# Tensor-engine instruction order between the dense trunk and the expert loop: router logits, filler matmuls, waits, count load and token transposes

A Trainium2 kernel in raw Bass, reviewed for correctness before it was run.

## The reference

~~~python
import jax
import jax.numpy as jnp
from jax import lax
import numpy as np
D_MODEL = 1024
BATCH = 1
SEQ = 256
DEPTH = 2
N_META = 16
LEAD = 128
PAD = LEAD - N_META
Q_BLOCK = 128
CHUNK = 64
EPS = 1e-6
NEG_INF = -1e30
MLA_HEADS = 8
MLA_Q_LORA = 256
MLA_KV_LORA = 128
MLA_NOPE = 64
MLA_ROPE = 32
MLA_V = 64
MLA_QK = MLA_NOPE + MLA_ROPE
MLA_VW = MLA_HEADS * MLA_V
ROPE_THETA = 10000.0
GLA_HEADS = 4
GLA_DK = 64
GLA_DV = 128
GLA_KW = GLA_HEADS * GLA_DK
GLA_VW = GLA_HEADS * GLA_DV
GLA_GATE_RANK = 16
GLA_GATE_NORM = 16.0
HGRN_HEADS = 4
HGRN_DK = 128
HGRN_DV = 128
HGRN_KW = HGRN_HEADS * HGRN_DK
HGRN_VW = HGRN_HEADS * HGRN_DV
N_BRANCH = 3
IN_SPLITS = (MLA_Q_LORA, MLA_KV_LORA, MLA_ROPE, GLA_KW, GLA_KW, GLA_VW, GLA_GATE_RANK, GLA_VW, HGRN_KW, HGRN_KW, HGRN_VW, HGRN_VW, N_BRANCH * D_MODEL)
IN_COLS = sum(IN_SPLITS)
D_FF = 2816
N_EXPERTS = 8
TOP_K = 2
D_EXPERT = 3584
MOE_BLOCK = 128
N_DENSE = (DEPTH + 1) // 2
N_MOE = DEPTH // 2
kernel_name = 'hybrid_mla_gla_hgrn2_moe_block'
def rmsnorm(x, g):
    xf = x.astype(jnp.float32)
    y = xf * lax.rsqrt(jnp.mean(xf * xf, axis=-1, keepdims=True) + EPS)
    return (y * g.astype(jnp.float32)).astype(x.dtype)
def rope(x, pos):
    half = x.shape[-1] // 2
    inv = ROPE_THETA ** (-jnp.arange(half, dtype=jnp.float32) / half)
    ang = pos.astype(jnp.float32)[:, None] * inv[None, :]
    cos = jnp.cos(ang)[None, :, None, :]
    sin = jnp.sin(ang)[None, :, None, :]
    xf = x.astype(jnp.float32)
    x1, x2 = xf[..., :half], xf[..., half:]
    return jnp.concatenate([x1 * cos - x2 * sin, x1 * sin + x2 * cos], axis=-1).astype(x.dtype)
def causal_block_attention(q, k, v):
    B, L, H, dq = q.shape
    padw = ((0, 0), (PAD, 0), (0, 0), (0, 0))
    qp, kp, vp = (jnp.pad(t, padw) for t in (q, k, v))
    Lp = L + PAD
    nb = Lp // Q_BLOCK
    key_pos = jnp.arange(Lp)
    key_ok = key_pos >= PAD
    q_blocks = qp.reshape(B, nb, Q_BLOCK, H, dq).transpose(1, 0, 2, 3, 4)
    scale = dq ** -0.5
    def attend(args):
        qb, i = args
        s = jnp.einsum('bqhd,bkhd->bhqk', qb, kp).astype(jnp.float32) * scale
        q_pos = i * Q_BLOCK + jnp.arange(Q_BLOCK)
        mask = (key_pos[None, :] <= q_pos[:, None]) & key_ok[None, :]
        p = jax.nn.softmax(jnp.where(mask, s, NEG_INF), axis=-1).astype(vp.dtype)
        return jnp.einsum('bhqk,bkhd->bqhd', p, vp)
    o = lax.map(attend, (q_blocks, jnp.arange(nb)))
    o = o.transpose(1, 0, 2, 3, 4).reshape(B, Lp, H, v.shape[-1])
    return o[:, PAD:]
def chunk_gated_linear_attention(q, k, v, log_g):
    dtype = v.dtype
    B, L, H, dk = q.shape
    dv = v.shape[-1]
    Lp = L + PAD
    N = Lp // CHUNK
    padw = ((0, 0), (PAD, 0), (0, 0), (0, 0))
    def to_chunks(t):
        return jnp.pad(t.astype(jnp.float32), padw).reshape(B, N, CHUNK, H, t.shape[-1])
    q, k, v, log_g = (to_chunks(t) for t in (q, k, v, log_g))
    b = jnp.cumsum(log_g, axis=2)
    b_ref = b[:, :, CHUNK // 2 - 1:CHUNK // 2]
    b_last = b[:, :, CHUNK - 1:CHUNK]
    causal = jnp.tril(jnp.ones((CHUNK, CHUNK), dtype=bool))
    a = jnp.einsum('bnihd,bnjhd->bnhij', q * jnp.exp(b - b_ref), k * jnp.exp(b_ref - b))
    a = jnp.where(causal, a, 0.0)
    o_intra = jnp.einsum('bnhij,bnjhv->bnihv', a, v)
    d_state = jnp.einsum('bnjhd,bnjhv->bnhdv', k * jnp.exp(b_last - b), v)
    decay = jnp.exp(b_last[:, :, 0])
    def step(S, inp):
        ds_n, dec_n = inp
        return dec_n[..., None] * S + ds_n, S
    _, s_prev = lax.scan(step, jnp.zeros((B, H, dk, dv), jnp.float32),
                         (jnp.moveaxis(d_state, 1, 0), jnp.moveaxis(decay, 1, 0)))
    s_prev = jnp.moveaxis(s_prev, 0, 1)
    o_inter = jnp.einsum('bnihd,bnhdv->bnihv', q * jnp.exp(b), s_prev)
    o = (o_intra + o_inter).reshape(B, Lp, H, dv)[:, PAD:]
    return o.astype(dtype)
def mla_branch(x_dq, x_dkv, x_kr, cq_norm, w_uq, ckv_norm, w_ukv, q_norm, k_norm):
    B, L, _ = x_dq.shape
    pos = jnp.arange(L, dtype=jnp.int32)
    q = (rmsnorm(x_dq, cq_norm) @ w_uq).reshape(B, L, MLA_HEADS, MLA_QK)
    kv = (rmsnorm(x_dkv, ckv_norm) @ w_ukv).reshape(B, L, MLA_HEADS, MLA_NOPE + MLA_V)
    k_rope = jnp.broadcast_to(x_kr[:, :, None, :], (B, L, MLA_HEADS, MLA_ROPE))
    k = jnp.concatenate([kv[..., :MLA_NOPE], k_rope], axis=-1)
    v = kv[..., MLA_NOPE:]
    q = rmsnorm(q, q_norm)
    k = rmsnorm(k, k_norm)
    q = jnp.concatenate([q[..., :MLA_NOPE], rope(q[..., MLA_NOPE:], pos)], axis=-1)
    k = jnp.concatenate([k[..., :MLA_NOPE], rope(k[..., MLA_NOPE:], pos)], axis=-1)
    return causal_block_attention(q, k, v).reshape(B, L, MLA_VW)
def gla_branch(x_q, x_k, x_v, x_gd, x_r, w_g2, b_g, o_norm):
    B, L, _ = x_q.shape
    log_g = jax.nn.log_sigmoid((x_gd @ w_g2 + b_g).astype(jnp.float32)) / GLA_GATE_NORM
    q = x_q.reshape(B, L, GLA_HEADS, GLA_DK) * (GLA_DK ** -0.5)
    k = x_k.reshape(B, L, GLA_HEADS, GLA_DK)
    v = x_v.reshape(B, L, GLA_HEADS, GLA_DV)
    o = chunk_gated_linear_attention(q, k, v, log_g.reshape(B, L, GLA_HEADS, GLA_DK))
    return rmsnorm(o, o_norm).reshape(B, L, GLA_VW) * jax.nn.silu(x_r)
def hgrn2_branch(x_q, x_f, x_i, x_g, lower_bound, o_norm):
    B, L, _ = x_q.shape
    f = lower_bound + (1.0 - lower_bound) * jax.nn.sigmoid(x_f.astype(jnp.float32))
    log_f = jnp.log(f)
    k = 1.0 - f
    q = jax.nn.silu(x_q)
    o = chunk_gated_linear_attention(q.reshape(B, L, HGRN_HEADS, HGRN_DK), k.reshape(B, L, HGRN_HEADS, HGRN_DK),
                                     x_i.reshape(B, L, HGRN_HEADS, HGRN_DV), log_f.reshape(B, L, HGRN_HEADS, HGRN_DK))
    return rmsnorm(o, o_norm).reshape(B, L, HGRN_VW) * jax.nn.silu(x_g)
def swiglu(u, w_gate, w_up, w_down):
    return (jax.nn.silu(u @ w_gate) * (u @ w_up)) @ w_down
def moe_swiglu(u, w_router, b_router, w_gate, w_up, w_down):
    B, L, D = u.shape
    T = B * L
    A = T * TOP_K
    xt = u.reshape(T, D)
    logits = (xt @ w_router + b_router).astype(jnp.float32)
    top_val, top_idx = lax.top_k(logits, TOP_K)
    gate = jax.nn.softmax(top_val, axis=-1)
    e_flat = top_idx.reshape(A)
    tok_flat = jnp.repeat(jnp.arange(T, dtype=jnp.int32), TOP_K)
    order = jnp.argsort(e_flat)
    e_sorted = e_flat[order]
    counts = jnp.bincount(e_flat, length=N_EXPERTS)
    start = jnp.cumsum(counts) - counts
    padded = (counts + MOE_BLOCK - 1) // MOE_BLOCK * MOE_BLOCK
    pend = jnp.cumsum(padded)
    pstart = pend - padded
    dest = pstart[e_sorted] + jnp.arange(A) - start[e_sorted]
    n_blocks = -(-A // MOE_BLOCK) + N_EXPERTS
    P = n_blocks * MOE_BLOCK
    slot_tok = jnp.zeros((P,), jnp.int32).at[dest].set(tok_flat[order])
    slot_w = jnp.zeros((P,), jnp.float32).at[dest].set(gate.reshape(A)[order])
    block_expert = jnp.minimum(jnp.searchsorted(pend, jnp.arange(n_blocks) * MOE_BLOCK, side='right'), N_EXPERTS - 1)
    def expert_block(args):
        tok, e = args
        xb = xt[tok]
        hb = jax.nn.silu(xb @ w_gate[e]) * (xb @ w_up[e])
        return hb @ w_down[e]
    y_slots = lax.map(expert_block, (slot_tok.reshape(n_blocks, MOE_BLOCK), block_expert))
    y_slots = y_slots.reshape(P, D) * slot_w[:, None].astype(u.dtype)
    return jnp.zeros((T, D), u.dtype).at[slot_tok].add(y_slots).reshape(B, L, D)
def setup_inputs(seed: int = 0) -> dict:
    key = jax.random.key(seed)
    keys = iter(jax.random.split(key, 40))
    f32 = jnp.float32
    def w(shape, fan_in):
        return jax.random.normal(next(keys), shape, f32) * (fan_in ** -0.5)
    def gain(shape):
        return 1.0 + 0.02 * jax.random.normal(next(keys), shape, f32)
    def small(shape, s):
        return s * jax.random.normal(next(keys), shape, f32)
    return {
        'x': jax.random.normal(next(keys), (BATCH, SEQ, D_MODEL), f32),
        'meta_tokens': small((N_META, D_MODEL), 1.0),
        'attn_norm': gain((DEPTH, D_MODEL)),
        'w_in': w((DEPTH, D_MODEL, IN_COLS), D_MODEL),
        'mla_cq_norm': gain((DEPTH, MLA_Q_LORA)),
        'w_mla_uq': w((DEPTH, MLA_Q_LORA, MLA_HEADS * MLA_QK), MLA_Q_LORA),
        'mla_ckv_norm': gain((DEPTH, MLA_KV_LORA)),
        'w_mla_ukv': w((DEPTH, MLA_KV_LORA, MLA_HEADS * (MLA_NOPE + MLA_V)), MLA_KV_LORA),
        'mla_q_norm': gain((DEPTH, MLA_QK)),
        'mla_k_norm': gain((DEPTH, MLA_QK)),
        'w_gla_g2': w((DEPTH, GLA_GATE_RANK, GLA_KW), GLA_GATE_RANK),
        'b_gla_g': small((DEPTH, GLA_KW), 0.1),
        'gla_o_norm': gain((DEPTH, GLA_DV)),
        'hgrn_lower_bounds': small((DEPTH, HGRN_KW), 0.1),
        'hgrn_o_norm': gain((DEPTH, HGRN_DV)),
        'w_mla_o': w((DEPTH, MLA_VW, D_MODEL), MLA_VW),
        'w_gla_o': w((DEPTH, GLA_VW, D_MODEL), GLA_VW),
        'w_hgrn_o': w((DEPTH, HGRN_VW, D_MODEL), HGRN_VW),
        'w_out': w((DEPTH, D_MODEL, D_MODEL), D_MODEL),
        'ffn_norm': gain((DEPTH, D_MODEL)),
        'w_ff_gate': w((N_DENSE, D_MODEL, D_FF), D_MODEL),
        'w_ff_up': w((N_DENSE, D_MODEL, D_FF), D_MODEL),
        'w_ff_down': w((N_DENSE, D_FF, D_MODEL), D_FF),
        'w_router': w((N_MOE, D_MODEL, N_EXPERTS), D_MODEL),
        'b_router': small((N_MOE, N_EXPERTS), 0.01),
        'w_exp_gate': w((N_MOE, N_EXPERTS, D_MODEL, D_EXPERT), D_MODEL),
        'w_exp_up': w((N_MOE, N_EXPERTS, D_MODEL, D_EXPERT), D_MODEL),
        'w_exp_down': w((N_MOE, N_EXPERTS, D_EXPERT, D_MODEL), D_EXPERT),
    }
def reference(x, meta_tokens, attn_norm, w_in, mla_cq_norm, w_mla_uq, mla_ckv_norm, w_mla_ukv, mla_q_norm, mla_k_norm,
              w_gla_g2, b_gla_g, gla_o_norm, hgrn_lower_bounds, hgrn_o_norm, w_mla_o, w_gla_o, w_hgrn_o, w_out,
              ffn_norm, w_ff_gate, w_ff_up, w_ff_down, w_router, b_router, w_exp_gate, w_exp_up, w_exp_down):
    B = x.shape[0]
    meta = jnp.broadcast_to(meta_tokens[None].astype(x.dtype), (B, N_META, D_MODEL))
    h = jnp.concatenate([meta, x], axis=1)
    L = h.shape[1]
    lbs = jax.nn.softmax(hgrn_lower_bounds.astype(jnp.float32), axis=0)
    lbs = jnp.cumsum(lbs, axis=0) - lbs[0]
    offsets = np.cumsum(IN_SPLITS)[:-1]
    for layer in range(DEPTH):
        u = rmsnorm(h, attn_norm[layer])
        (mla_dq, mla_dkv, mla_kr, gla_q, gla_k, gla_v, gla_gd, gla_r,
         hgrn_q, hgrn_f, hgrn_i, hgrn_g, gate_logits) = jnp.split(u @ w_in[layer], offsets, axis=-1)
        o_mla = mla_branch(mla_dq, mla_dkv, mla_kr, mla_cq_norm[layer], w_mla_uq[layer], mla_ckv_norm[layer],
                           w_mla_ukv[layer], mla_q_norm[layer], mla_k_norm[layer])
        o_gla = gla_branch(gla_q, gla_k, gla_v, gla_gd, gla_r, w_gla_g2[layer], b_gla_g[layer], gla_o_norm[layer])
        o_hgrn = hgrn2_branch(hgrn_q, hgrn_f, hgrn_i, hgrn_g, lbs[layer], hgrn_o_norm[layer])
        gates = jax.nn.sigmoid(gate_logits).reshape(B, L, N_BRANCH, D_MODEL)
        mixed = (gates[:, :, 0] * (o_mla @ w_mla_o[layer])
                 + gates[:, :, 1] * (o_gla @ w_gla_o[layer])
                 + gates[:, :, 2] * (o_hgrn @ w_hgrn_o[layer]))
        h = h + mixed @ w_out[layer]
        u = rmsnorm(h, ffn_norm[layer])
        if layer % 2 == 0:
            i = layer // 2
            h = h + swiglu(u, w_ff_gate[i], w_ff_up[i], w_ff_down[i])
        else:
            i = layer // 2
            h = h + moe_swiglu(u, w_router[i], b_router[i], w_exp_gate[i], w_exp_up[i], w_exp_down[i])
    return h[:, N_META:]
_drawn_inputs = setup_inputs
def setup_inputs(seed=0):
    import zlib
    import numpy as np
    out = dict(_drawn_inputs(seed))
    spreads = {}
    factors = {'mla_cq_norm': 8.0,
     'mla_ckv_norm': 4.665,
     'mla_q_norm': 6.479,
     'mla_k_norm': 8.0,
     'hgrn_lower_bounds': 16.973,
     'hgrn_o_norm': 3.103,
     'gla_o_norm': 3.77,
     'b_router': 23.187}
    for name, (base, spread) in spreads.items():
        noise = np.random.default_rng([zlib.crc32(name.encode()), seed]).standard_normal(out[name].shape)
        drawn = base * np.exp(spread * noise) if base else spread * noise
        out[name] = jnp.asarray(drawn.astype(out[name].dtype))
    for name, factor in factors.items():
        out[name] = (out[name] * factor).astype(out[name].dtype)
    return out
~~~

## The kernel before

This version passed the check below.

Parts that the change does not touch are left out, as marked.

~~~python
from contextlib import ExitStack
import concourse.bass as bass
import numpy as np
from concourse import mybir
F32, F32R, I32 = mybir.dt.float32, mybir.dt.float32r, mybir.dt.int32
ALU = mybir.AluOpType
ACT = mybir.ActivationFunctionType
AX = mybir.AxisListType
P = 128
D = 1024
KD = D // P
META = 16
SEQ = 256
T = META + SEQ
DEPTH = 2
EPS = 1e-6
NEG = -1e30
GUARD = 40.0
HEADS, NOPE, ROPE, VDIM = 8, 64, 32, 64
QK = NOPE + ROPE
CH = 64
NCH = 5
LP = NCH * CH
OFF = CH - META
GLA_DK = 64
FF = 2816
NF = FF // P
NE = 8
DE = 3584
SWAP = np.roll(np.arange(ROPE), ROPE // 2)
COL = dict(dq=0, dkv=256, kr=384, gq=416, gk=672, gv=928, gd=1440, r=1456,
           hq=1968, hf=2480, hi=2992, hg=3504, gate=4016)
BLOCKS = ((0, META), (META, P), (META + P, P))
RAW, HI, LOOK, LOOK_LO = 6, 4, 3, 2
MRAW = 14
AHEAD = 2
ROWS = 32
N_T = 3
HALVES = (2, 3)
CAPS = tuple(ROWS * n for n in HALVES)
CAP = ROWS * N_T
PAIR_CAP = sum(CAPS)
FIRST_T = (0, HALVES[0])
TILES = sum(HALVES)
NQ = P // ROWS
MAX_PAIRS = 8
DQ = D // NQ
STRIPS = ((0, 1024), (1024, 1024), (2048, 1024), (3072, 512))
WIDE = STRIPS[:-1]
BOTH = 2
HALF_P = P // 2
N_DN = DE // P // 2
# ... lines 53 to 61 left out
GATE_UP, GATE_END, UP_END = expert_order()
GU = len(GATE_UP)
ITEM = GU + N_DN
PAIR = 2 * ITEM
SCATTER_AT = 2
GATHER_AT = 12
TURNED_AT = 16
LOOP_SLOT = 16
MORE = (-1, 64, 128, 192, 1e9), (0, 64, 96, 160, 224)
FEW = (1, 1, 1, 1, 0), (1, -1, 1, 1, 1)
MANY = (0, 0, 0, 0, 0), (0, 1, 0, 0, 0)
STEPS = len(FEW[0])
# ... lines 74 to 86 left out
PCOL = {}
# ... lines 88 to 94 left out
NPAR = param_columns()
# ... lines 96 to 178 left out
LATE = dict(ss=(0, 1), vm=(1, 0), qk=(0, 1), nrm=(0, 1), sc=(2, 1), rc=(1, 0), pt=(1, 1), pv=(0, 1),
# ... lines 180 to 211 left out
def bass_hybrid_trunk(nc, A, out):
    jobs, shares = build_schedule()
    NG = len(jobs)
# ... lines 215 to 230 left out
    PE_PART = {"ss", "vm", "qk", "nrm", "sc", "pt", "pv", "gz", "vt", "kt", "ds", "a", "o", "n"}
    ACT_PART = {"ss", "vm", "qk", "nrm", "sc", "rc", "pt", "ot", "gz", "pre", "scan", "mul1", "mul2", "vt", "kt",
                "o"}
    DVE_PART = {"ss", "qk", "ks", "nrm", "sc", "rc", "pt", "pv", "ot", "gz", "scan", "mul1", "mul2", "mul3", "kt",
# ... lines 235 to 237 left out
    MLA_NAMES = {"ss", "vm", "qk", "ks", "nrm", "sc", "rc", "pt", "pv", "ot"}
# ... lines 239 to 246 left out
    ORDER = {1: 0, 2: 1, 0: 2}
# ... lines 248 to 251 left out
    with ExitStack() as ctx:
        def sb(name, shape, dt=F32, c=ctx):
            return c.enter_context(nc.sbuf_tensor(name, shape, dt))
        def sem(name):
            return ctx.enter_context(nc.semaphore(name))
        bank = [ctx.enter_context(nc.psum_tensor(f"bank{i}", [P, 512], F32)) for i in range(8)]
        hT = sb("hT", [P, KD, T])
        mixed = sb("mixed", [P, KD, T])
        rr = sb("rr", [P, T])
        C = sb("C", [P, A["consts"].shape[1]])
# ... lines 262 to 272 left out
        for name, n in CONSTS:
            cc[name] = slice(at, at + n)
            at += n
        ident, ones = C[:, cc["ident"]], C[:, cc["ones"]]
        mix = ExitStack()
        gt = sb("gt", [P, KD, T], c=mix)
# ... lines 279 to 283 left out
        UH = sb("UH", [P, KD, T], F32R, mix)
        UL = sb("UL", [P, KD, T], F32R, mix)
        ez = sb("ez", [P, 2, T], c=mix)
        tok = ExitStack()
        OH = sb("OH", [P, 4, T], F32R, tok)
        OL = sb("OL", [P, 4, T], F32R, tok)
        Q, K, G, B, X, QE, KE = (sb(n, [P, 2, LP], c=tok) for n in ("Q", "K", "G", "B", "X", "QE", "KE"))
# ... lines 291 to 293 left out
        VT = sb("VT", [P, 4, T], c=tok)
        V = sb("V", [P, 2, 512], c=tok)
        V0 = sb("V0", [P, 512], c=tok)
        KLT = sb("KLT", [P, 4, 256], c=tok)
        S = sb("S", [P, 4, 4, P], c=tok)
        AT = sb("AT", [P, 2, 3 * P], c=tok)
        AT_RT = sb("AT_RT", [P, 2, T], c=tok)
# ... lines 301 to 303 left out
        O = sb("O", [P, 2, 4, T], c=tok)
# ... lines 305 to 321 left out
        OT = sb("OT", [P, 4, T], c=tok)
        tok.close()
        dense = ExitStack()
        HH = sb("HH", [P, NF, T], F32R, dense)
        HL = sb("HL", [P, NF, T], F32R, dense)
        XH = sb("XH", [P, KD, T], F32R, dense)
        XL = sb("XL", [P, KD, T], F32R, dense)
# ... lines 329 to 356 left out
        MC = sb("MC", [P, A["moe_consts"].shape[1]])
# ... lines 358 to 363 left out
        slot_rows = nc.dram_tensor("slot_rows", (P, 8), F32, kind="Internal").ap()
# ... lines 365 to 386 left out
        router_landed = sem("router_landed")
        moe_const, turned_u, turned_h = sem("moe_const"), sem("turned_u"), sem("turned_h")
        u_whole, u_hi, u_split = sem("u_whole"), sem("u_hi"), sem("u_split")
        utok_made, acc_loaded = sem("utok_made"), sem("acc_loaded")
        logits_ready, router_diff, router_exp = sem("logits_ready"), sem("router_diff"), sem("router_exp")
        chosen, ranked, items_ready = sem("chosen"), sem("ranked"), sem("items_ready")
# ... lines 393 to 397 left out
        scattered, added, last_scattered, last_added = (
            sem("scattered"), sem("added"), sem("last_scattered"), sem("last_added"))
        x_gathered, x_front, x_back = sem("x_gathered"), sem("x_front"), sem("x_back")
        chunk_done, sg_made, h_made, h_turned = sem("chunk_done"), sem("sg_made"), sem("h_made"), sem("h_turned")
        y_made = sem("y_made")
# ... lines 403 to 438 left out
        def _(sp):
            def load_chunk(e, k):
                sp.dma_start(chunk[k % MRAW][:], expert_chunk(e, k)).then_inc(mlanded[k % MRAW], 16)
            def first_chunks(g):
                last_wo = J(DEPTH - 1, "wo", 3)
                if g == NG - AHEAD - 1:
                    sp.wait_ge(stream_done, last_wo["part"] + last_wo["parts"])
                    sp.wait_ge(mix_done, 16 * DEPTH)
                    sp.dma_start(MC[:], A["moe_consts"]).then_inc(moe_const, 16)
                if NG - AHEAD - 1 <= g < NG - 1:
                    load_chunk(0, g - (NG - AHEAD - 1))
            for n in range(KD // 2):
                sp.dma_start(hT[:, 2 * n:2 * n + 2, :], A["tokens"][:, 2 * n:2 * n + 2, :]).then_inc(x_landed[n], 16)
            sp.dma_start(par[:], A["params"]).then_inc(par_landed, 16)
            for g, (layer, kind, i) in enumerate(jobs):
# ... lines 454 to 523 left out
        def _(act):
            st = Steps(act, act_step)
            A_ = nc.scalar.activation
# ... lines 527 to 534 left out
            def square(phase, m):
                if phase == 0:
                    act.wait_ge(x_landed[m // 2], 16)
                else:
                    drained(act, norm_after[phase] + m)
                A_(gt[:, m, :], hT[:, m, :], ACT.Square).then_inc(norm_sq, 1)
            def raw_hi(m):
                drained(act, norm_after[1] + m)
                A_(XH[:, m, :], hT[:, m, :], ACT.Copy,
                   scale=par[:, 0, PCOL["ffn"] + m:PCOL["ffn"] + m + 1]).then_inc(x_hi, 1)
            def root(phase):
# ... lines 546 to 667 left out
            def la(unit, name, i):
                scale = 1.0 / 16 if unit % 3 == 0 else 1.0
                layer = unit // 3
                L = bank[6 + i % 2]
# ... lines 672 to 728 left out
            phase = 1
            for g in range(NG):
                if g + LOOK < NG:
                    split_hi(g + LOOK)
                if g in norm_before:
# ... lines 734 to 767 left out
            for half in range(2):
                act.wait_ge(turned_h, half + 1)
                A_(acc[:, 0, half * 512:(half + 1) * 512], bank[2 + half][:], ACT.Copy).then_inc(acc_loaded, 1)
            act.wait_ge(x_gathered, 1)
            A_(xt[:, 0:HALVES[0], 0:4, :], bank[4][:, 0:4 * CAPS[0]].rearrange("p (k t r) -> p t k r", k=4, r=ROWS),
               ACT.Copy).then_inc(x_front, 1)
            for half in range(2):
                act.wait_ge(turned_h, half + 3)
                A_(acc[:, 1, half * 512:(half + 1) * 512], bank[6 + half][:], ACT.Copy).then_inc(acc_loaded, 1)
            act.wait_ge(count_ready, 2)
            n_pairs = act.value_load(nit_i[0:1, 0:1], min_val=1, max_val=MAX_PAIRS)
            act.sem_inc(sg_made, 1)
            act.preload_act_table_set("silu_and_others")
            with nc.Fori(0, n_pairs, engines=bass.OrderedEngineSet([act.engine]), hint_back_edge=True) as i:
                for h, tiles in enumerate(HALVES):
                    t0 = FIRST_T[h]
                    for k in range(ITEM):
                        if h == 0 and k in (GATHER_AT, GU):
# ... lines 786 to 788 left out
                            A_(xt[:, a:b, 0:4, :], bank[6][:, 0:4 * ROWS * (b - a)].rearrange(
                                "p (k t r) -> p t k r", k=4, r=ROWS), ACT.Copy).then_inc(x_front, 1)
                        if k in GATE_END:
                            s_ = GATE_END.index(k)
# ... lines 793 to 806 left out
        def _(dve):
            st = Steps(dve, dve_step)
            E = nc.vector
            TT, TS, STT, CP = E.tensor_tensor, E.tensor_scalar, E.scalar_tensor_tensor, E.tensor_copy
# ... lines 811 to 817 left out
            def norm(phase, gain):
                dve.wait_ge(norm_r, phase + 1)
                for k in range(KD + 2):
                    if k < KD:
                        STT(mixed[:, k, :], hT[:, k, :], gain[:, k:k + 1], rr[:], ALU.mult, ALU.mult).then_inc(u_whole, 1)
                    if k >= 2:
                        m = k - 2
# ... lines 825 to 843 left out
            def evacuate(g):
# ... lines 845 to 898 left out
                elif kind in ("wout", "fd"):
                    m = i if kind == "wout" else i // 3
                    dve.wait_ge(stream_done, j["part"] + 1)
                    TT(hT[:, m, c], hT[:, m, c], ps, ALU.add).then_inc(free, 1)
                    if kind == "wout" and layer == DEPTH - 1:
                        drained(dve, o)
                        TS(mixed[:, m, c], hT[:, m, c], gains[-1][:, m:m + 1], None, ALU.mult).then_inc(u_whole, 1)
                elif kind == "fg":
                    dve.wait_ge(stream_done, j["part"] + 1)
# ... lines 908 to 921 left out
            def raw_lo(m):
                dve.wait_ge(x_hi, m + 1)
                STT(XL[:, m, :], hT[:, m, :], par[:, 0, PCOL["ffn"] + m:PCOL["ffn"] + m + 1],
                    XH[:, m, :].bitcast(F32), ALU.mult, ALU.subtract).then_inc(x_ready, 1)
            def finish(g):
# ... lines 927 to 1040 left out
            def la(unit, name, i):
                layer, u = divmod(unit, 3)
                L = bank[6 + i % 2]
# ... lines 1044 to 1136 left out
            for m in range(1, KD, 2):
                dve.wait_ge(x_landed[m // 2], 16)
                st(TT(gt[:, m, :], hT[:, m, :], hT[:, m, :], ALU.mult))
                dve.wait_ge(norm_sq, squares_of_act(0, m - 1))
                st.wait()
# ... lines 1142 to 1167 left out
            phase = 1
            for g in range(NG):
                if g in ff_start:
                    raw_lo(KD - 1)
                if g + LOOK_LO < NG:
                    split_lo(g + LOOK_LO)
                if g in norm_before:
# ... lines 1175 to 1190 left out
            R = lambda n: rt[:, n, :, :]
# ... lines 1192 to 1318 left out
            st.wait()
            dve.wait_ge(acc_loaded, 4)
            dve.wait_ge(count_ready, 2)
            n_pairs = dve.value_load(nit_i[0:1, 0:1], min_val=1, max_val=MAX_PAIRS)
# ... lines 1323 to 1396 left out
        def _(pe):
            MM, TR = pe.matmul, pe.transpose
# ... lines 1399 to 1460 left out
            def mla(layer, name, i):
# ... lines 1462 to 1488 left out
                elif name == "nrm":
# ... lines 1490 to 1492 left out
                    M = Ma if p else Mb
# ... lines 1494 to 1499 left out
                elif name == "sc":
                    pe.wait_ge(mla_dve, N(layer, "nrm", i, "dve"))
                    q_, k_ = qk[:, p, 0, :], qk[:, p, 1, :]
                    MM(Ma[:, 0:272], q_[:, 144:272], k_, start=True, stop=True)
                    ins = MM(Ma[:, 272:416], q_[:, 16:144], k_[:, 0:144], start=True, stop=True)
                    if asks(layer) == 0:
                        ins = MM(Ma[:, 416:432], q_[:, 0:P], k_[:, 0:16], start=True, stop=True)
                    ins.then_inc(mla_psum, 1)
                elif name == "pt":
                    pe.wait_ge(mla_act, N(layer, "rc", i, "act"))
                    TR(Mb[:, 0:128], pr[:, p, 288:416], ident)
                    TR(Mb[:, 128:256], pr[:, p, 16:144], ident)
                    TR(Mb[:, 256:384], pr[:, p, 144:272], ident)
                    TR(Ma[:, 144:272], pr[:, p, 0:P], ident)
                    ins = TR(Ma[:, 16:144], pr[:, p, 272:272 + P], ident)
                    if asks(layer) == 0:
                        ins = TR(Ma[0:META, 0:16], pr[0:META, p, 416:432], ident[0:META, 0:META])
                    ins.then_inc(mla_psum, 1)
                elif name == "pv":
                    pe.wait_ge(mla_act, N(layer, "pt", i, "act"))
                    pe.wait_ge(mla_dve, N(layer, "pt", i, "dve"))
                    for b, (lo_, keys) in enumerate(((asks(layer), ptm), (META, ptf), (META + P, ptf))):
                        for q in range(2):
                            c = slice((i - 1 + q) * VDIM, (i + q) * VDIM)
                            w_ = (slice(asks(layer), T), slice(0, 256), slice(256, 384))[b]
                            ins = MM(bank[2][VDIM * q:VDIM * q + VDIM, lo_:T], vtok[:, b, c], keys[:, q, w_],
                                     start=b == 0, stop=b == 2)
                    ins.then_inc(mla_psum, 1)
            def la(unit, name, i):
                layer, u = divmod(unit, 3)
                L = bank[6 + i % 2]
                nh = heads_of(unit)
                if name == "gz":
                    drained(pe, J(layer, "gd", 0)["out"])
                    pe.wait_ge(small_landed, 48 * (layer + 1))
                    if layer:
                        pe.wait_ge(la_dve, N(unit - 1, "n", 1, "dve"))
                    for t in range(2):
                        ins = MM(bank[6 + t][:, 0:T], wg2[:, t * P:(t + 1) * P], gdT[:], start=True, stop=True)
                    ins.then_inc(la_psum, 1)
                elif name == "vt":
                    if i == 0:
                        o = J(layer, "v", 3 if u == 0 else 5 + 2 * (u - 1))["out"]
                        drained(pe, o)
                        drained(pe, o - 1)
                    if i == 2:
                        pe.wait_ge(la_act, N(unit, "vt", 0, "act"))
                    elif u == 0:
                        pe.wait_ge(la_dve, N(unit, "gz", 0, "dve"))
                    else:
                        pe.wait_ge(la_dve, N(unit - 1, "n", heads_of(unit - 1) - 2 + i, "dve"))
                    c0 = BLOCKS[i][0]
                    for h in range(nh):
                        ins = TR(L[:, h * P:(h + 1) * P], VT[:, h, c0:c0 + P], ident)
                    ins.then_inc(la_psum, 1)
                elif name == "kt":
                    pe.wait_ge(la_act, N(unit, "vt", 2 - i, "act"))
                    pe.wait_ge(la_dve, N(unit, "mul3", 0, "dve"))
                    for lo_ in (OFF, CH) if i == 0 else (3 * CH,):
                        for t in range(2):
                            c0 = (t + 2 * (lo_ == CH)) * P
                            ins = TR(L[:, c0:c0 + P], K[:, t, lo_:lo_ + P], ident)
                    ins.then_inc(la_psum, 1)
                elif name == "ds":
                    if u == 1:
                        pe.wait_ge(la_act, N(unit, "kt", 1, "act"))
                        pe.wait_ge(la_dve, N(unit, "mul3", 0, "dve"))
                    else:
                        pe.wait_ge(la_dve, N(unit, "kt", 1, "dve"))
                    pe.wait_ge(la_act, N(unit, "vt", 2, "act"))
                    where = [(2 * i, 0, 64), (2 * i + 1, 64, 128)] if u == 0 else [(i, 0, 128)]
                    for c in range(4):
                        for h, a, b in where:
                            v = V[:, (c - 1) // 2, h * P:(h + 1) * P] if c else V0[:, h * P:(h + 1) * P]
                            ins = MM(L[a:b, c * P:(c + 1) * P], KLT[:, c, i * P + a:i * P + b], v,
                                     start=True, stop=True)
                    ins.then_inc(la_psum, 1)
                elif name == "a":
                    if i < 2:
                        pe.wait_ge(la_dve, N(unit, "ds", 1, "dve"))
                    else:
                        pe.wait_ge(la_dve, N(unit, "n", i - 2, "dve"))
                    t, a, b = (i // 2, 64 * (i % 2), 64 * (i % 2) + 64) if u == 0 else (i, 0, P)
                    for n in range(2):
                        c = slice(CH + n * P, CH + (n + 1) * P)
                        ins = MM(L[:, n * P:(n + 1) * P], KE[a:b, t, c], QE[a:b, t, c], start=True, stop=True)
                    if asks(layer) == 0:
                        ins = MM(L[:, 256:272], KE[a:b, t, OFF:OFF + P], QE[a:b, t, OFF:CH], start=True, stop=True)
                    ins.then_inc(la_psum, 1)
                elif name == "o":
                    pe.wait_ge(la_dve, N(unit, "a", i, "dve"))
                    t = i // 2 if u == 0 else i
                    h = slice(i * P, (i + 1) * P)
                    if asks(layer) == 0:
                        MM(L[:, 256:384], AT[:, i % 2, 256:384], V0[:, h], start=True, stop=True)
                    for n in range(2):
                        MM(L[:, n * P:(n + 1) * P], AT[:, i % 2, n * P:(n + 1) * P], V[:, n, h], start=n == 0, stop=False,
                           skip_group_check=True)
                    for n in range(2):
                        for half in range(2):
                            c = 1 + 2 * n + half
                            ins = MM(L[half * CH:(half + 1) * CH, n * P:(n + 1) * P], Q[:, t, c * CH:(c + 1) * CH],
                                     S[:, c - 1, i, :], start=False, stop=True, skip_group_check=True)
                    ins.then_inc(la_psum, 1)
                elif name == "n":
                    pe.wait_ge(la_dve, N(unit, "o", i, "dve"))
                    for c0, n in ((META, 0), (META + P, 1)):
                        ins = TR(L[:, c0:c0 + P], ob[:, i % 2, n * P:(n + 1) * P], ident)
                    if asks(layer) == 0:
                        ins = TR(L[:, 0:META], ob[0:META, i % 2, 256:384], ident[0:META, 0:META])
                    ins.then_inc(la_psum, 1)
            def keep_busy(n):
                for _ in range(n):
                    MM(bank[3][:, 0:T], ez[:, 0, 0:P], ez[:, 0, :], start=True, stop=True)
            pe.wait_ge(zero_made, 1)
            keep_busy(4)
            pe.wait_ge(ones_landed, 16)
            pe.wait_ge(zeroed, 1)
            norm(0)
            keep_busy(2)
            def logits(k):
                pe.wait_ge(u_whole, KD * whole_before[len(norm_before) + 1] + k + 1)
                for b in range(2):
                    ins = MM(bank[4 + b][:, 0:NE], mixed[:, k, META + b * P:META + (b + 1) * P], wr[:, k, :],
                             start=k == 0, stop=k == KD - 1)
                return ins
            pe.wait_ge(const_landed, 16)
            phase = 1
            for g in range(NG):
                if g in norm_before and g not in ff_start:
                    norm(phase)
                    phase += 1
                for half in range(2):
                    stream(g, half)
                    if g in ff_start and half == 0:
                        norm(phase)
                        phase += 1
                    for s in shares["pe"].get(2 * g + half, ()):
                        if s[1] in PE_PART:
                            (mla if s[1] in MLA_NAMES else la)(*s)
                if NG - 6 <= g < NG - 2:
                    if g == NG - 6:
                        pe.wait_ge(router_landed, 32)
                    logits(g - NG + 6)
            pe.wait_ge(sq_added, (KD - 2) * phase)
            for b in range(2):
                MM(bank[2 + b][:, 0:1], gt[:, 0, META + b * P:META + (b + 1) * P], ones[:, 0:1], start=True, stop=False)
            for k in (4, 5):
                logits(k)
            pe.wait_ge(norm_sq, squares_of_act(phase, KD - 1))
            for b in range(2):
                ins = MM(bank[2 + b][:, 0:1], gt[:, KD - 1, META + b * P:META + (b + 1) * P], ones[:, 0:1],
                         start=False, stop=True)
            ins.then_inc(norm_sum, 1)
            logits(6)
            logits(7).then_inc(logits_ready, 1)
            def turn_tokens(src, first, b, done):
                for half in range(2):
                    for k in range(4):
                        ins = TR(bank[first + half][:, k * P:(k + 1) * P],
                                 src[:, 4 * half + k, META + b * P:META + (b + 1) * P], ident)
                    ins.then_inc(done, 1)
            drained(pe, last_out)
            turn_tokens(mixed, 0, 0, turned_u)
            turn_tokens(mixed, 6, 1, turned_u)
            pe.wait_ge(norm_r, phase + 1)
            turn_tokens(hT, 2, 0, turned_h)
            pe.wait_ge(chosen, 1)
            pe.wait_ge(moe_const, 16)
            cs = rt[:, 6, :, :]
            MM(bank[5][:, 0:8], tri, cs[:, 0, :], start=True, stop=True)
            for c0, last_w in ((8, tri), (16, ones)):
                MM(bank[5][:, c0:c0 + 8], ones, cs[:, 0, :], start=True, stop=False)
                ins = MM(bank[5][:, c0:c0 + 8], last_w, cs[:, 1, :], start=False, stop=True)
            ins.then_inc(ranked, 1)
            def gather(bank0, h):
                cap = CAPS[h]
                for half in range(2):
                    for k in range(4):
                        for b in range(2):
                            c0 = (4 * half + k) * P
                            ins = MM(bank[bank0 + half][:, k * cap:(k + 1) * cap], utok[:, b, c0:c0 + P],
                                     sel[h][:, b, :], start=b == 0, stop=b == 1)
                    ins.then_inc(x_gathered, 1)
            def scatter(bank0, b, tiles):
                for t in tiles:
                    for q in range(NQ):
                        rows = slice(q * ROWS, (q + 1) * ROWS)
                        ins = MM(bank[bank0 + q][:, b * DQ:(b + 1) * DQ], turned_w[rows, t, b * P:(b + 1) * P],
                                 ysb[rows, t, :], start=t == 0, stop=t == TILES - 1)
                return ins
            pe.wait_ge(utok_made, 4)
            pe.wait_ge(sel_made, 1)
            pe.wait_ge(ranks_read, 1)
            gather(4, 0)
            turn_tokens(hT, 6, 1, turned_h)
            pe.wait_ge(x_front, 1)
            pe.wait_ge(acc_loaded, 4)
            pe.wait_ge(count_ready, 2)
            n_pairs = pe.value_load(nit_i[0:1, 0:1], min_val=1, max_val=MAX_PAIRS)
            with nc.Fori(0, n_pairs, engines=bass.OrderedEngineSet([pe.engine]), hint_back_edge=True,
                         head_slot={pe.engine: LOOP_SLOT}) as i:
                for h, tiles in enumerate(HALVES):
                    done = 2 * len(STRIPS)
                    for k in range(ITEM):
                        kk = h * ITEM + k
                        if h == 0 and k == SCATTER_AT:
                            pe.wait_ge(turned_w_made, i + 1)
                            pe.wait_ge(y_made, i * 2 + 1)
                            pe.wait_ge(x_back, i * 2 + 1)
                            for b in range(2):
                                ins = scatter(4, b, range(TILES))
                            ins.then_inc(scattered, 1)
                        if h == 0 and k in (GATHER_AT, GU):
                            n = int(k == GU)
                            pe.wait_ge(sel_made, i * 2 + (n + 2))
                            if n == 0:
                                pe.wait_ge(added, i + 2)
                            else:
                                pe.wait_ge(x_front, i * 2 + 2)
                                pe.wait_ge(x_back, i * 2 + 2)
                            gather(6, 1 - n)
                        if h == 1 and k == GU:
                            pe.wait_ge(y_made, i * 2 + 2)
                        pe.wait_ge(mlanded[k % MRAW], i * (PAIR // MRAW * 16) + (kk // MRAW + 1) * 16)
                        w_ = chunk[k % MRAW]
                        if k < GU:
                            s_, which, kt0 = GATE_UP[k]
                            b_ = 2 if which == 1 else 0
                            if k == 0:
                                pe.wait_ge(x_front, i * 2 + (h + 1))
                                pe.wait_ge(h_made, i * done + (h * len(STRIPS) + 1))
                            if k == 2:
                                pe.wait_ge(x_back, i * 2 + (h + 1))
                            if kt0 == 0:
                                pe.wait_ge(h_made if which == 1 else sg_made, i * done + (h * len(STRIPS) + s_ + 1))
                            for r in range(2):
                                for t in range(tiles):
                                    for q in range(NQ):
                                        ins = MM(bank[b_ + t // 2][q * ROWS:(q + 1) * ROWS, t % 2 * DQ:(t % 2 + 1) * DQ],
                                                 xt[:, FIRST_T[h] + t, kt0 + r, :],
                                                 w_[:, (r * NQ + q) * DQ:(r * NQ + q + 1) * DQ],
                                                 start=kt0 + r == 0 and t % 2 == 0, stop=kt0 + r == KD - 1,
                                                 skip_group_check=t < 2)
                        else:
                            d = k - GU
                            for r in range(2):
                                f = 2 * d + r
                                s_, j = h_block(f)
                                if j == 0:
                                    pe.wait_ge(h_turned, i * done + (h * len(STRIPS) + s_ + 2))
                                for t in range(tiles):
                                    at = turned_at(s_, t, j, tiles)
                                    for q in range(NQ):
                                        ins = MM(bank[4 + t // 2][q * ROWS:(q + 1) * ROWS, t % 2 * DQ:(t % 2 + 1) * DQ],
                                                 turned_hs[:, at:at + ROWS],
                                                 w_[:, (r * NQ + q) * DQ:(r * NQ + q + 1) * DQ],
                                                 start=f == 0 and t % 2 == 0, stop=f == DE // P - 1,
                                                 skip_group_check=t < 2)
                        ins.then_inc(chunk_done, 1)
            pe.wait_ge(turned_w_made, n_pairs + 1)
            pe.wait_ge(x_front, n_pairs * 2 + 1)
            pe.wait_ge(x_back, n_pairs * 2 + 1)
            scatter(0, 0, range(HALVES[0]))
            pe.wait_ge(y_made, n_pairs * 2 + 1)
            scatter(0, 0, range(HALVES[0], TILES)).then_inc(last_scattered, 1)
            scatter(4, 1, range(TILES)).then_inc(last_scattered, 1)
CONSTS = [("ident", P), ("ones", P), ("cos", T), ("smask", 432), ("cmask", P),
          ("reset", LP), ("pair", P)]
MOE_CONSTS = [("iota", P), ("tri", P), ("more", STEPS * NE), ("sizes", 2 * STEPS * NE), ("twice", NE),
              ("items", NE), ("rows", 8)]
def constants():
    c = {n: np.zeros((P, w), np.float32) for n, w in CONSTS}
    p = np.arange(P)
    c["ident"][p, p] = 1
    c["ones"][:] = 1
    half = ROPE // 2
    inv = np.float32(10000.0) ** (-np.arange(half, dtype=np.float32) / np.float32(half))
    ang = np.arange(T, dtype=np.float32)[None, :] * inv[:, None].astype(np.float32)
    c["cos"][NOPE:QK] = np.concatenate([np.cos(ang)] * 2)
    c["cos"][QK:P] = np.concatenate([-np.sin(ang), np.sin(ang)])
    for c0, q0, n in ((0, META + P, T), (T, META, META + P), (T + META + P, 0, META)):
        c["smask"][:, c0:c0 + n] = np.where(np.arange(n)[None, :] <= q0 + p[:, None], 0, NEG)
    j, i = np.arange(CH)[:, None], np.arange(CH)[None, :]
    c["cmask"][0:CH, 0:CH] = j <= i
    c["cmask"][CH:P, CH:P] = j <= i
    c["pair"][:] = p[:, None] // NOPE == p[None, :] // NOPE
    c["reset"][:] = (np.arange(LP) % CH != 0)[None, :]
    out = np.concatenate([c[n] for n, _ in CONSTS], 1).astype(np.float32)
    first = np.arange(NE) > 0
    table = lambda rows: np.tile(np.stack([np.asarray(r, np.float32)[first.astype(int)] for r in zip(*rows)]).reshape(1, -1),
                                 (P, 1))
    m = dict(iota=np.tile(p[None, :], (P, 1)), tri=p[:, None] < p[None, :], more=table(MORE),
             sizes=np.concatenate([table(FEW), table(MANY)], 1), twice=np.tile(2 * np.arange(NE)[None, :], (P, 1)),
             items=np.tile(np.arange(NE)[None, :], (P, 1)), rows=np.zeros((P, 8)))
    m["rows"][:, 0:TILES] = p[:, None] % ROWS + ROWS * np.arange(TILES)[None, :] - PAIR_CAP
    moe = np.concatenate([m[n] for n, _ in MOE_CONSTS], 1).astype(np.float32)
    return out, moe
WEIGHTS = ["w_gla_g2", "w_router", "b_router"]
def expert_chunks(a):
    out = np.empty((NE, ITEM, P, 2048), np.float32)
    of_h = np.concatenate([hidden_row(b) for b in range(DE // P)])
    gu = [np.asarray(a[n])[0].reshape(NE, KD, P, DE) for n in ("w_exp_gate", "w_exp_up")]
    for k, (s, which, kt) in enumerate(GATE_UP):
        c0, w = STRIPS[s]
        for n, m in enumerate((0, 1) if which == BOTH else (which,)):
            part = gu[m][:, kt:kt + 2, :, c0:c0 + w].transpose(0, 2, 1, 3)
            out[:, k].reshape(NE, P, 2, 1024)[:, :, :, n * w:(n + 1) * w] = part
    dn = np.asarray(a["w_exp_down"])[0][:, of_h].reshape(NE, N_DN, 2, P, D)
    out[:, GU:] = dn.transpose(0, 1, 3, 2, 4).reshape(NE, N_DN, P, 2048)
    return out
def lay_out(a):
    ins = {n: np.ascontiguousarray(a[n]) for n in WEIGHTS + []}
    tokens = np.concatenate([np.asarray(a["meta_tokens"]), np.asarray(a["x"])[0]], 0)
    ins["tokens"] = np.ascontiguousarray(tokens.T.reshape(KD, P, T).transpose(1, 0, 2))
    par = np.zeros((P, DEPTH, NPAR), np.float32)
    src = dict(attn="attn_norm", ffn="ffn_norm", cq="mla_cq_norm", ckv="mla_ckv_norm", qn="mla_q_norm",
               kn="mla_k_norm", bg="b_gla_g", glao="gla_o_norm", hgrno="hgrn_o_norm", lb="hgrn_lower_bounds")
    for name, key in src.items():
        v = np.asarray(a[key])
        for layer in range(DEPTH):
            rows = min(P, v.shape[1])
            cols = v[layer].reshape(-1, rows).T
            if name in ("qn", "kn"):
                par[rows:P, layer, PCOL[name]] = cols[NOPE + SWAP, 0]
            par[0:rows, layer, PCOL[name]:PCOL[name] + cols.shape[1]] = cols
    ins["w_exp"] = expert_chunks(a)
    uq = np.asarray(a["w_mla_uq"]).reshape(DEPTH, 2, P, HEADS, QK)
    uq = np.concatenate([uq, uq[..., NOPE + SWAP]], 4).transpose(0, 2, 1, 3, 4)
    ukv = np.asarray(a["w_mla_ukv"]).reshape(DEPTH, P, HEADS, NOPE + VDIM)
    ins["w_ukv"] = np.concatenate([ukv[..., h].reshape(DEPTH, P, -1) for h in (slice(0, NOPE), slice(NOPE, None))], 2)
    ins["w_uq"] = np.ascontiguousarray(uq.reshape(DEPTH, P, 2, HEADS * P))
    jobs = build_schedule()[0]
    ins["w_dense"] = np.zeros((len(jobs), P, KD * P), np.float32)
    for g, (layer, kind, i) in enumerate(jobs):
        tile = dense_tile(a, layer, kind, i)
        ins["w_dense"][g, :, 0:tile.shape[1]] = tile
    ins["params"] = par
    ins["consts"], ins["moe_consts"] = constants()
    return ins
def kernel(**inputs):
    import concourse.bacc as _bacc
    from concourse.bass_utils import run_bass_kernel_spmd as _run
    nc = _bacc.Bacc("TRN2", target_bir_lowering=False, num_devices=1)
    arrays = {f"in_{n}": a for n, a in lay_out(inputs).items()}
    A = {n[3:]: nc.dram_tensor(n, a.shape, mybir.dt.from_np(a.dtype), kind="ExternalInput").ap()
         for n, a in arrays.items()}
    out = nc.dram_tensor("out", (1, SEQ, D), F32, kind="ExternalOutput").ap()
# ... lines 1848 to 1850 left out
~~~

## The change

The change shortens the tensor engine's idle time at the hand-over from the dense trunk to the expert loop. A fifth router-logit step runs inside the streaming loop, and three filler matmuls keep the array busy while the selection matrices are built. The pair count is loaded into its register before the last block of `hT` is transposed, so the transposes run directly ahead of the loop. The waits on `x_front` and `acc_loaded` are left to the places in the loop that overwrite the banks concerned.

~~~diff
--- before.py
+++ after.py
@@ -1636,17 +1636,16 @@
                         phase += 1
                     for s in shares["pe"].get(2 * g + half, ()):
                         if s[1] in PE_PART:
                             (mla if s[1] in MLA_NAMES else la)(*s)
-                if NG - 6 <= g < NG - 2:
+                if NG - 6 <= g < NG - 1:
                     if g == NG - 6:
                         pe.wait_ge(router_landed, 32)
                     logits(g - NG + 6)
             pe.wait_ge(sq_added, (KD - 2) * phase)
             for b in range(2):
                 MM(bank[2 + b][:, 0:1], gt[:, 0, META + b * P:META + (b + 1) * P], ones[:, 0:1], start=True, stop=False)
-            for k in (4, 5):
-                logits(k)
+            logits(5)
             pe.wait_ge(norm_sq, squares_of_act(phase, KD - 1))
             for b in range(2):
                 ins = MM(bank[2 + b][:, 0:1], gt[:, KD - 1, META + b * P:META + (b + 1) * P], ones[:, 0:1],
                          start=False, stop=True)
@@ -1688,23 +1687,24 @@
                         ins = MM(bank[bank0 + q][:, b * DQ:(b + 1) * DQ], turned_w[rows, t, b * P:(b + 1) * P],
                                  ysb[rows, t, :], start=t == 0, stop=t == TILES - 1)
                 return ins
             pe.wait_ge(utok_made, 4)
+            for _ in range(3):
+                MM(bank[0][:, 0:T], ident, C[:, 0:T], start=True, stop=True)
             pe.wait_ge(sel_made, 1)
             pe.wait_ge(ranks_read, 1)
             gather(4, 0)
-            turn_tokens(hT, 6, 1, turned_h)
-            pe.wait_ge(x_front, 1)
-            pe.wait_ge(acc_loaded, 4)
             pe.wait_ge(count_ready, 2)
             n_pairs = pe.value_load(nit_i[0:1, 0:1], min_val=1, max_val=MAX_PAIRS)
+            turn_tokens(hT, 6, 1, turned_h)
             with nc.Fori(0, n_pairs, engines=bass.OrderedEngineSet([pe.engine]), hint_back_edge=True,
                          head_slot={pe.engine: LOOP_SLOT}) as i:
                 for h, tiles in enumerate(HALVES):
                     done = 2 * len(STRIPS)
                     for k in range(ITEM):
                         kk = h * ITEM + k
                         if h == 0 and k == SCATTER_AT:
+                            pe.wait_ge(acc_loaded, 4)
                             pe.wait_ge(turned_w_made, i + 1)
                             pe.wait_ge(y_made, i * 2 + 1)
                             pe.wait_ge(x_back, i * 2 + 1)
                             for b in range(2):
~~~

## The check

The check is the build for the chip, then a run in the instruction-level simulator with its race detector on. The run must end, and the outputs must be finite and agree with the reference within bounds. The ways it can end:

A. it passes
B. a data race: two accesses to the same memory (SBUF, PSUM or DRAM) that nothing orders, a PSUM bank conflict among them
C. a semaphore race: a wait that different increments can meet, or an increment or clear that is not ordered with a wait and can change what the wait sees
D. deadlock or hang: instructions wait on each other for ever, whether the build finds the cycle, the simulator stops, or the run times out
E. NaN or inf turns up in an output or on the way
F. wrong values: finite, but they differ from the reference by more than the check allows
G. a read of memory that was never written or still holds another tile's data, or an access out of bounds
H. the build refuses the kernel: no space, an operand or instruction that the hardware rules do not allow, or a check of the builder such as low-precision accumulation
I. the chip stops the program with an error

## The review, before the run

**Removed pre-loop waits (highest risk).** Two waits no longer stand before the loop.
- `x_front >= 1` protects `xt` and ACT's read of bank 4. At i=0, h=0, k=0 the loop still executes `pe.wait_ge(x_front, i * 2 + (h + 1))`, which is 1. Nothing between the old place and that wait writes bank 4 or reads `xt`.
- `acc_loaded >= 4` protects ACT's copies of banks 2, 3, 6 and 7. It now stands at `SCATTER_AT` = 2, before `scatter(4, ...)` writes banks 4 to 7. Bank 4 is covered at k=0, and bank 5 by `x_back` in the same block.

Chunks k=0 and k=1 now run before the `acc_loaded` wait, so they must not write bank 2 or 3.
- They use `b_ = 2 if which == 1 else 0`. `expert_order` is not shown.
- The `x_back` wait at k=2 fits a first strip whose gate chunks are k=0..3 (kt0 = 0, 2, 4, 6), with up chunks from k=4.
- The gate goes to bank 0 only, because half 0 has two tiles and `t // 2` is 0.
- k=0 also waits for `h_made >= 1`. If DVE gives that first credit after its own `dve.wait_ge(acc_loaded, 4)`, the banks are ordered a second time.

The wait repeats with the constant 4 on each trip. The visible increments total four, and a count that never falls passes at once on later trips.

**Transposes after the count wait.** `turn_tokens(hT, 6, 1, turned_h)` now follows `pe.wait_ge(count_ready, 2)`.
- A deadlock needs `count_ready` to depend on `turned_h` 3 or 4, hence on `acc_loaded` 4.
- ACT only consumes `count_ready` after its copies. DVE waits `acc_loaded` 4 and then `count_ready` 2.
- The increments must therefore come from DVE code before that point or from another engine working on the routing result. Neither has an evident reason to need the transposed residual.
- The producers are not shown, so this place deserves the least trust.
- `x_gathered` still precedes the transposes, so ACT's `x_front` copy is not held up.
- Banks 6 and 7 last held transposed `mixed`, and `utok_made >= 4` covers their readers. `turned_h` still reaches 3 and 4 in ACT's order.

**Filler matmuls.** `MM(bank[0][:, 0:T], ident, C[:, 0:T], ...)` writes 272 fp32 columns of one bank, below 512.
- Bank 0 last held transposed `mixed`. Four bank evacuations make four `utok_made` increments, and PE waits for 4 just above.
- The next user of bank 0 is PE's own gate matmul. Its `start` at t=0 clears the written-bits over the bank in each quadrant, as the Trainium skill's page "PSUM — Partial Sum Buffer" describes. Bits left by the filler cannot leak into the t=1 accumulation.
- `C[:, 0:272]` is `ident`, `ones` and 16 columns of `cos`, all filled on the host. PE has waited for `ones_landed` and `const_landed`, and both layers have since used the constants. `C` lives on the outer stack, so no later tensor reuses its space.
- Both operands are F32, and nothing reads the result.

**Logit order.** `g - NG + 6` now runs over 0..4, then come `logits(5)`, 6 and 7. Each k occurs once, `start` stays on 0 and `stop` on 7.
- If the last eight jobs are `wout` 0..7, `logits(4)` at g = NG-2 needs job NG-4. That is the same lag of two jobs as the earlier steps had.
- The accumulations in banks 4 and 5 were already open across `stream(NG-1)`, so no new overlap appears.
- `router_landed` is still waited for at k=0.

**Other points.** `value_load` still precedes `Fori`, and the transposes between them use static addresses. The chunk waits and `chunk_done` counts do not change. The logits keep their order of summation, so the numerics are identical.

Chances: A 0.86, B 0.05, C 0.01, D 0.04, E 0.005, F 0.015, G 0.01, H 0.005, I 0.005.

Forecast: A

## The result

The version passed the check. It also gave the right result on a Trainium2 chip.

## An earlier try

An earlier version of this change failed with a data race:

~~~text
RaceCondition: Single-core race (core 0)
READ(ez) without proper synchronization with prior op WRITE(top) which is Activation instruction #1012, but this READ is only synchronized with Activation instructions through #1011.
Prior Instruction I-3995 : ACT Activation wait:S[router_diff]>=1 out=[dt.float32@top_set+2:[[8, 128], [4, 2]]] in=[dt.float32@top_set+2:[[8, 128], [4, 2]], 0, 1, 0] func=ActivationFunctionType.Exp  update:S[router_exp]++1
Current Instruction I-13559 :  PE Matmult wait:S[utok_made]>=4 out=[dt.float32@bank0_set:[[512, 128], [1, 272]]] in=[dt.float32@ez_set:[[544, 128], [1, 272]], dt.float32@ez_set:[[544, 128], [1, 128]]] start_tensor_calc=True stop_tensor_calc=True tile_size=(128, 128) tile_position=(0, 0) 
~~~

From that version to this one:

~~~diff
--- before.py
+++ after.py
@@ -1602,21 +1602,21 @@
                                      S[:, c - 1, i, :], start=False, stop=True, skip_group_check=True)
                     ins.then_inc(la_psum, 1)
                 elif name == "n":
                     pe.wait_ge(la_dve, N(unit, "o", i, "dve"))
                     for c0, n in ((META, 0), (META + P, 1)):
                         ins = TR(L[:, c0:c0 + P], ob[:, i % 2, n * P:(n + 1) * P], ident)
                     if asks(layer) == 0:
                         ins = TR(L[:, 0:META], ob[0:META, i % 2, 256:384], ident[0:META, 0:META])
                     ins.then_inc(la_psum, 1)
-            def keep_busy(n, b=3):
+            def keep_busy(n):
                 for _ in range(n):
-                    MM(bank[b][:, 0:T], ez[:, 0, 0:P], ez[:, 0, :], start=True, stop=True)
+                    MM(bank[3][:, 0:T], ez[:, 0, 0:P], ez[:, 0, :], start=True, stop=True)
             pe.wait_ge(zero_made, 1)
             keep_busy(4)
             pe.wait_ge(ones_landed, 16)
             pe.wait_ge(zeroed, 1)
             norm(0)
             keep_busy(2)
             def logits(k):
                 pe.wait_ge(u_whole, KD * whole_before[len(norm_before) + 1] + k + 1)
                 for b in range(2):
@@ -1682,19 +1682,20 @@
                     ins.then_inc(x_gathered, 1)
             def scatter(bank0, b, tiles):
                 for t in tiles:
                     for q in range(NQ):
                         rows = slice(q * ROWS, (q + 1) * ROWS)
                         ins = MM(bank[bank0 + q][:, b * DQ:(b + 1) * DQ], turned_w[rows, t, b * P:(b + 1) * P],
                                  ysb[rows, t, :], start=t == 0, stop=t == TILES - 1)
                 return ins
             pe.wait_ge(utok_made, 4)
-            keep_busy(3, 0)
+            for _ in range(3):
+                MM(bank[0][:, 0:T], ident, C[:, 0:T], start=True, stop=True)
             pe.wait_ge(sel_made, 1)
             pe.wait_ge(ranks_read, 1)
             gather(4, 0)
             pe.wait_ge(count_ready, 2)
             n_pairs = pe.value_load(nit_i[0:1, 0:1], min_val=1, max_val=MAX_PAIRS)
             turn_tokens(hT, 6, 1, turned_h)
             with nc.Fori(0, n_pairs, engines=bass.OrderedEngineSet([pe.engine]), hint_back_edge=True,
                          head_slot={pe.engine: LOOP_SLOT}) as i:
                 for h, tiles in enumerate(HALVES):
~~~

## Which parts matter

Each of these was run through the same check:

- the change without its part at lines 1692 to 1692 (from `pe.wait_ge(sel_made, 1)`) of the kernel before: passed the check
- the change without its part at lines 1695 to 1700 (from `turn_tokens(hT, 6, 1, turned_h)`) of the kernel before: passed the check
- the change without its part at lines 1707 to 1707 (from `pe.wait_ge(turned_w_made, i + 1)`) of the kernel before: failed with a data race ("PsumBankConflict: PSUM bank conflict (core 0): PE WRITE(bank6) and the earlier Activation READ(bank6) both use PSUM bank 6, partitions 0-31, and nothing orders them: the earlier instruction is Activation instruction #1016 and engine PE is only synchronized with Activation instructions through #1015. Two engines may not access one 2048-byte PSUM bank within the same 32-partition quadrant at the same time, reads included and whether or not their bytes overlap (here partitions 0-127 on Activation and 0-127 on PE): the bank is one single-ported RAM per parti")

## Why

The full change passed, and the runs with a part left out show which of its lines carry weight.

**Banks 6 and 7 against ACT's copies.** `turn_tokens(hT, 6, 1, turned_h)` fills both banks, and ACT reads them with `A_(acc[:, 1, half * 512:(half + 1) * 512], bank[6 + half][:], ACT.Copy).then_inc(acc_loaded, 1)`. The tensor engine's next writes there come from `scatter(4, b, range(TILES))`. With b=0 and t=0, q runs over banks 4, 5, 6 and 7, so the third matmul of the first trip's scatter is the first to touch bank 6.

`pe.wait_ge(acc_loaded, 4)` at `SCATTER_AT` stands ahead of it in the same block. Leaving out that line gave the bank 6 conflict: the tensor engine was ordered after ACT only through #1015, and the read was #1016. That fits the ACT code, where the `x_front` copy comes just before the bank 6 copy. The other waits ahead of the scatter (`x_front`, `h_made`, `x_back`, `turned_w_made`, `y_made`) therefore do not replace it.

`act.sem_inc(sg_made, 1)` also follows both copies in ACT's program. It is not attached to either copy, and the Trainium skill's page "PSUM — Partial Sum Buffer" says that an increment by the sequencer alone does not signal completion of earlier engine work. Whether k=0 waits on `sg_made` depends on `GATE_UP`, which is left out.

**Banks 2, 3 and 4.** ACT copies banks 2 and 3 first, then makes the first `x_front` copy out of bank 4. The loop's `pe.wait_ge(x_front, i * 2 + (h + 1))` is 1 at the first k=0, so it covers all three banks. The old `pe.wait_ge(x_front, 1)` was redundant. The old `acc_loaded` wait could move down as far as the scatter, but it could not be dropped. Keeping the old order of that block together with the loop's wait also passed.

**After the loop.** `scatter(4, 1, ...)` uses banks 4 to 7 again. It relies on the loop body having run once, and `value_load` declares `min_val=1`. A count of zero was not run.

**Filler matmuls.** The earlier try read `ez` for them and failed. `ez` is allocated on `mix`, and the tool reported the read of `ez` against ACT's write of `top`. The two evidently share bytes by then. The write is the Activation that waits on `router_diff` and increments `router_exp`, and `utok_made >= 4` does not order it before the filler. `C` is allocated on the outer `ctx`, so the operands `ident` and `C[:, 0:T]` stay valid. The 272 columns are `ident`, `ones` and 16 columns of `cos`, and they fit in one bank.

Bank 0 is free after `pe.wait_ge(utok_made, 4)`. Its next use opens with `start` on the first tile. Leaving the filler out also passed, so the result does not depend on it.

**Count before transposes.** `pe.wait_ge(count_ready, 2)` now precedes the transposes that release the last two `turned_h` waits. Had the increments that bring `count_ready` to 2 needed those transposes, the program would have hung. The run ended, so they do not.

**Logits.** k = 0 to 4 run in the job loop, then 5, 6 and 7. Each k occurs once, with `start` on 0 and `stop` on 7. No run isolates this part; it is supported by the runs that passed, each of which contained it.

**Open.** The speed gain, other routings with other pair counts, and the code left out that produces `count_ready`, `utok_made` and `x_back` are not settled here.

## On a chip

This version gave the right result on a Trainium2 chip, so the usual gap is closed for that run; this rests on the reported result. It does not show that the fillers or the new order save time, and no chip run with other inputs or pair counts is reported. No chip run of the failing variants is reported; by the skill page on PSUM, a bank conflict such as the one reported raises an error there when the two accesses overlap in time, and can also give wrong data.

## The review in hindsight

The forecast was right. Two steps decided it: placing the moved wait "before `scatter(4, ...)` writes banks 4 to 7", which the left-out run confirms as necessary, and "`C` lives on the outer stack, so no later tensor reuses its space", which is exactly the point on which the earlier try failed.

One step was weaker than the code allowed: "Chunks k=0 and k=1 now run before the `acc_loaded` wait, so they must not write bank 2 or 3." ACT's program copies banks 2 and 3 before the first `x_front` copy, and the tensor engine waits for `x_front` at k=0. Those banks were already free, whichever of them the chunks wrote, so guessing at `expert_order` was unnecessary.

The fallback, that `h_made` might order the banks "a second time", was offered only as a condition. The left-out run speaks against it: the tensor engine had passed its `h_made` wait and was still ordered only through #1015. The place named as least trusted, the producers of `count_ready`, held.

## What to carry to other kernels

When a wait is moved later, list every bank and buffer it protected and find the first conflicting access to each after the old place, reads included; the wait must stand before the earliest such access that no other wait covers. Read the releasing engine's program in order, because here an increment attached to a later ACT instruction also covered that engine's earlier reads, but not the reads that follow it; an increment by the sequencer alone, or by a later DMA, gives no such cover unless that engine has first waited for those reads or drained. Before a filler instruction takes an old tensor as operand, check which allocation stack holds it, since a read whose result nobody uses can still race with writes to whatever now occupies those bytes.
